# A change to a kernel

A Trainium2 kernel in raw Bass. Each change is traced through the code before it is run; then its result is given, and at the end why.

## The inputs

From the reference program:

~~~python
D_MODEL = 1024
BATCH = 1
SEQ = 512
DEPTH = 1
POOL_WIDTH = D_MODEL // 2
POOL_WINDOWS = (2, 4, 8, 16)
N_POOL_GROUPS = len(POOL_WINDOWS)
POOL_GROUP = POOL_WIDTH // N_POOL_GROUPS
HEAD_DIM = 64
N_HEADS = (D_MODEL // 2) // HEAD_DIM
N_KV = 2
HEADS_PER_KV = N_HEADS // N_KV
Q_WIDTH = N_HEADS * HEAD_DIM
KV_WIDTH = N_KV * HEAD_DIM
CMP_STRIDE = 16
CMP_BLOCK = 2 * CMP_STRIDE
CMP_HIDDEN = 4 * HEAD_DIM
SLC_BLOCK = 64
N_SELECT = 16
WINDOW = 512
Q_BLOCK = SLC_BLOCK
ALIBI_MAX = 8.0
MIX_SIZES = (POOL_WIDTH, Q_WIDTH, KV_WIDTH, KV_WIDTH, KV_WIDTH, KV_WIDTH, KV_WIDTH, KV_WIDTH, 3 * N_HEADS, 2 * D_MODEL)
MIX_IN = sum(MIX_SIZES)
V_SLOTS = (3, 5, 7)
D_FF = 2816
ALPHA = (2.0 * DEPTH) ** 0.25
BETA = (8.0 * DEPTH) ** -0.25
LN_EPS = 1e-5
NEG = -1e30
FORCE = 1e9
kernel_name = 'hybrid_pool_nsa_macaron_block'
~~~

The reference program's inputs, by name, type and shape:

~~~text
x: float32 [1, 512, 1024]
c: float32 [1, 1024]
ln_in_g: float32 [1024]
ln_in_b: float32 [1024]
w_ada: float32 [1, 1024, 9216]
b_ada: float32 [1, 9216]
ffn1_w_in: float32 [1, 1024, 5632]
ffn1_w_out: float32 [1, 2816, 1024]
ln1_g: float32 [1, 1024]
ln1_b: float32 [1, 1024]
w_mix_in: float32 [1, 1024, 3864]
pool_w: float32 [1, 4, 128, 128]
pool_scale: float32 [1, 512]
cmp_pos_k: float32 [1, 32, 64]
cmp_k_w1: float32 [1, 2048, 256]
cmp_k_w2: float32 [1, 256, 64]
cmp_pos_v: float32 [1, 32, 64]
cmp_v_w1: float32 [1, 2048, 256]
cmp_v_w2: float32 [1, 256, 64]
w_branch_a: float32 [1, 512, 1024]
w_branch_b: float32 [1, 512, 1024]
w_mix_out: float32 [1, 1024, 1024]
ln2_g: float32 [1, 1024]
ln2_b: float32 [1, 1024]
ffn2_w_in: float32 [1, 1024, 5632]
ffn2_w_out: float32 [1, 2816, 1024]
ln3_g: float32 [1, 1024]
ln3_b: float32 [1, 1024]
~~~

## The kernel

This version passes the check below. Parts that the changes do not touch are left out, as marked.

~~~python
import math
from contextlib import ExitStack
import numpy as np
import concourse.bass as bass
from concourse import mybir
F32 = mybir.dt.float32
F32R = mybir.dt.float32r
ALU = mybir.AluOpType
ACT = mybir.ActivationFunctionType
AX = mybir.AxisListType
P = 128
D = 1024
T = 512
KT = D // P
# ... lines 15 to 28 left out
ALPHA = 2.0 ** 0.25
# ... lines 30 to 45 left out
C_BADA, C_LNG, C_LNB, C_PSCALE, C_C = 0, 72, 104, 136, 140
N_COLS = 148
# ... lines 48 to 63 left out
ROW_BANK = {1: [7, 5], 2: [7, 1], 3: [7]}
# ... lines 65 to 81 left out
AHEAD = 2
WARM, WARM_SUMS, WARM_AGAIN = 9, 1, 2
X_LOADS = [(0, 2), (2, 4), (4, 6), (6, 7), (7, 8)]
X_LOAD_OF = [0, 0, 1, 1, 2, 2, 3, 4]
SQ_ACT = [2, 4, 6]
SQ_DVE = [m for m in range(KT) if m not in SQ_ACT]
# ... lines 88 to 101 left out
O_SCR = O_ACC + 3 * 4096
O_REGION = O_SCR + 4 * 2048
# ... lines 104 to 110 left out
def part(h):
    return slice(HALF * h, HALF * h + HALF)
# ... lines 113 to 119 left out
def build(nc, xT, cols, ada_w, ada1, ffn_in, ffn_out, mix_w, pool_w, branch_w, mixout_w,
          w1, w2, pos, ident_in, dist_in, cbias_in, cmask_in, icnt_in, out):
    with ExitStack() as ctx:
# ... lines 123 to 125 left out
        X = at("X", [P, KT, T], O_X)
# ... lines 127 to 134 left out
        scr = at("scr", [P, 4, T], O_SCR)
        hh = at("hh", [P, KT, T], O_ADARAW)
        hbuf = at("hbuf", [P, KT, T], O_REGION + 20480)
# ... lines 138 to 141 left out
        R = O_REGION
        cpad = at("cpad", [P, KT, 32], R + 86016)
# ... lines 144 to 182 left out
        colv = at("colv", [P, N_COLS], o + 1536)
        ada = at("ada", [P, 72], o + 2144)
        mod = at("mod", [P, 6, 8], o + 2432)
        cact = at("cact", [P, 8], o + 2624)
# ... lines 187 to 197 left out
        psum = ctx.enter_context(nc.psum_tensor("psum", [P, 8, T], F32))
        def bank(n, w=T):
            return psum[:, n, 0:w]
        def sem(name):
            return ctx.enter_context(nc.semaphore(name))
# ... lines 203 to 205 left out
        x_landed = [sem(f"x_landed{i}") for i in range(len(X_LOADS))]
# ... lines 207 to 211 left out
        cols_landed = sem("cols_landed")
# ... lines 213 to 219 left out
        c_tanh = sem("c_tanh")
# ... lines 221 to 227 left out
        dve_chain = sem("dve_chain")
        act_chain = sem("act_chain")
        s_added = sem("s_added")
        q_added = sem("q_added")
        sq_done = sem("sq_done")
        x_squared = sem("x_squared")
        x_squared_act = sem("x_squared_act")
        h0_made = sem("h0_made")
        h0_hi = sem("h0_hi")
        stats_ready = sem("stats_ready")
        stats_small = sem("stats_small")
        rows_ready = sem("rows_ready")
        rows_copied = sem("rows_copied")
        cpad_made = sem("cpad_made")
        x_summed = sem("x_summed")
        x_sums_taken = sem("x_sums_taken")
        x_stats = sem("x_stats")
        first_rows = sem("first_rows")
        first_rows_taken = sem("first_rows_taken")
        first_cols = sem("first_cols")
        first_mod = sem("first_mod")
        first_scale = sem("first_scale")
        last_columns = sem("last_columns")
        tokens_turned = sem("tokens_turned")
        shift_made = sem("shift_made")
        last_parts = sem("last_parts")
        tokens_act = sem("tokens_act")
        tokens_dve = sem("tokens_dve")
        turned_back = sem("turned_back")
        last_act = sem("last_act")
        last_dve = sem("last_dve")
        first_half_out = sem("first_half_out")
        last_squared = sem("last_squared")
        last_summed = sem("last_summed")
        last_mean = sem("last_mean")
        last_centre = sem("last_centre")
        last_turned = sem("last_turned")
        pool_centred = sem("pool_centred")
        pool_xhat = sem("pool_xhat")
        cmp_turned = sem("cmp_turned")
        cmp_hidden_T = sem("cmp_hidden_T")
        var_done = sem("var_done")
        std_done = sem("std_done")
        mod_ready = sem("mod_ready")
        scaled = sem("scaled")
        xhat_done = sem("xhat_done")
# ... lines 274 to 348 left out
        def _(sp):
# ... lines 350 to 409 left out
            for i, (a, z) in enumerate(X_LOADS):
                sp.dma_start(X[:, a:z, :], xT[:, a:z, :]).then_inc(x_landed[i], 16)
            sp.dma_start(colv[:, :], cols[:, :]).then_inc(cols_landed, 16)
            sp.dma_start(ident[:, :], ident_in[:, :]).then_inc(ident_landed, 16)
            for kind, i in FIRST_LOADS:
                if kind == "half":
                    cols_ = slice(512 * i, 512 * i + 512)
                    sp.dma_start(raw[:, 0, cols_], ffn_in[0, 0, 0, :, cols_]).then_inc(raw_landed[0] if i else half_landed, 16)
# ... lines 418 to 454 left out
                for q in range(2 * (i % 3), 2 * (i % 3) + 2):
                    ada_unit("mix", i // 3, q)
            for m in range(1, KT):
                p = B_MIXOUT + m
                panel(p, mixout_w[m, :, :], slot=p % 2)
            feed_forward(2)
            for i, m in enumerate(range(KT)):
                sp.wait_ge(first_half_out, i + 1)
                sp.dma_start(out[m, :, part(0)], X[:, m, part(0)]).then_inc(out_stored, 16)
            for i in range(KT // 2):
                sp.wait_ge(last_act, i + 1)
                sp.wait_ge(last_dve, i + 1)
                sp.dma_start(out[2 * i:2 * i + 2, :, part(1)].rearrange("m p t -> p m t"),
                             X[:, 2 * i:2 * i + 2, part(1)]).then_inc(out_stored, 16)
            sp.wait_ge(out_stored, 16 * (KT + KT // 2))
        @block.gpsimd
        def _(gp):
            gp.memset(ones[:, :], 1.0).then_inc(memset_done, 1)
            gp.memset(cpad[:, :, :], 0.0).then_inc(memset_done, 1)
            gp.memset(inv[:, 0:2], 0.5 / D)
            gp.memset(inv[:, 2:4], 1.0 / D).then_inc(memset_done, 1)
            def split(p, slot):
                gp.wait_ge(split_hi, p + 1)
                gp.tensor_tensor(w_lo[:, slot, :], raw[:, slot % 2, :], w_hi[:, slot, :].bitcast(F32),
                                 ALU.subtract).then_inc(split_done, 1)
            def half_panel(p, h):
                if h == 0:
                    gp.wait_ge(split_hi, p + 1)
                cols_ = slice(512 * h, 512 * h + 512)
                gp.tensor_tensor(w_lo[:, p % 4, cols_], raw[:, p % 2, cols_], w_hi[:, p % 4, cols_].bitcast(F32),
                                 ALU.subtract).then_inc(split_done if h else half_split, 1)
            def own_split(i):
                p = OWN_FROM + i
                gp.wait_ge(split_hi, p + 1)
                gp.tensor_tensor(late_lo[:, i, :], raw[:, p % 2, :], late_hi[:, i, :].bitcast(F32),
                                 ALU.subtract).then_inc(split_done, 1)
            def splits(start, end):
                head, tail = -(-start // 4), end // 4
                if head >= tail:
                    for p in range(start, end):
                        split(p, p % 4)
                    return
                for p in range(start, 4 * head):
                    split(p, p % 4)
                with gp.Fori(head, tail) as it:
# ... lines 500 to 503 left out
            def whole_h():
                gp.wait_ge(h_low_dve, low_ready(1, 1, 0)[1])
                gp.tensor_tensor(hh[:, 0, :], h_hi[:, 0, :].bitcast(F32), h_lo[:, 0, :].bitcast(F32), ALU.add)
                gp.wait_ge(split_hi, P_GATE + 1)
                gp.tensor_tensor(hh[:, 5, part(0)], h_hi[:, 5, part(0)].bitcast(F32), h_lo[:, 5, part(0)].bitcast(F32),
                                 ALU.add).then_inc(split_done, 1)
            def alibi(j, heads=(0, 1)):
                if j >= 2:
                    gp.wait_ge(shifted, 16 * (j - 1))
                if j == 1:
                    gp.wait_ge(v_turned, 2)
                for hd in heads:
                    gp.tensor_scalar(abias[j % 2][:, hd, :], dist[:, :], 2.0 ** -(HPG * hd + j + 1), None,
                                     ALU.mult).then_inc(bias_made, 1)
            def normalize(u):
                for t in range(TT - 1):
                    gp.wait_ge(scales_made, 3 * u + 1 + t // 2)
                    for hd in range(2):
                        n = 8 * u + 2 * t + hd
                        pr = Pr[:, u % 2, hd, P_OFF[t]:P_OFF[t] + P * (t + 1)]
                        gp.tensor_scalar(pr, pr, pscl[:, n:n + 1], None, ALU.mult).then_inc(probs_pool, 1)
            def low(L, h, m):
                gp.wait_ge(h_hi_done, 8 + 16 * (L - 1) + 8 * h + m + 1)
                gp.tensor_tensor(h_lo[:, m, part(h)], hh[:, m, part(h)], h_hi[:, m, part(h)].bitcast(F32),
                                 ALU.subtract).then_inc(h_low_pool, 1)
            for L, end in ((1, B_MIX), (2, B_FFN2)):
                if L == 1:
                    for h in range(2):
                        gp.wait_ge(split_hi if h else first_hi, 1)
                        cols_ = slice(512 * h, 512 * h + 512)
                        gp.tensor_tensor(w_lo[:, 0, cols_], raw[:, 0, cols_], w_hi[:, 0, cols_].bitcast(F32),
                                         ALU.subtract).then_inc(split_done if h else first_lo, 1)
                    gp.wait_ge(split_done, 1 + SPLITS_DVE)
                    splits(1 + SPLITS_DVE, end + 2)
                    half_panel(end + 2, 0)
                if L == 2:
# ... lines 540 to 542 left out
                    gp.wait_ge(mixc_landed, 16 * 5)
# ... lines 544 to 572 left out
            gp.wait_ge(rows_copied, 3)
            for m in LAST_POOL:
                gp.tensor_tensor(X[:, m, part(0)], X[:, m, part(0)], scr[:, 3, 0:HALF],
                                 ALU.subtract).then_inc(pool_centred, 1)
            gp.wait_ge(rows_copied, 4)
            for i, m in enumerate(LAST_POOL):
                gp.wait_ge(pool_centred, i + 1)
                gp.tensor_tensor(X[:, m, part(0)], X[:, m, part(0)], scr[:, 3, HALF:], ALU.mult).then_inc(pool_xhat, 1)
        @block.tensor
        def _(pe):
            def product(o_, wslot, kk, xh, xl, first, last, w=(w_hi, w_lo)):
                ws = slice(kk * P, (kk + 1) * P)
# ... lines 585 to 599 left out
            def first_modulation_rows(k):
                b = 6 + k % 2
                pe.wait_ge(ada0_landed[k], 16)
                if k == 0:
                    pe.wait_ge(cpad_made, 1)
                if k >= 2:
                    pe.wait_ge(first_mod, k - 1)
                for r in range(KT):
                    q = r % 4
                    ins = pe.matmul(psum[32 * q:32 * q + 32, b, 0:2 * P], cpad[:, r, :],
                                    ada_first[k][:, r, :], start=(r < 4), stop=(r >= 4))
                ins.then_inc(first_rows, 1)
            def first_modulation_cols(k):
                b = 6 + k % 2
                pe.wait_ge(first_rows_taken, k + 1)
                for i in range(2):
                    ins = pe.transpose(psum[:, b, 2 * P + P * i:3 * P + P * i], arow[:, k, P * i:P * i + P],
                                       ident[:, :])
                ins.then_inc(first_cols, 1)
            def first_norm():
                part_of = inv[:, 2:3].broadcast_to([P, 32])
                pe.wait_ge(memset_done, 3)
                for i, (a, z) in enumerate(X_LOADS):
                    pe.wait_ge(x_landed[i], 16)
                    for m in range(a, z):
                        q = 32 * (m % 2)
# ... lines 626 to 636 stand in the diff
                pe.wait_ge(ident_landed, 16)
                for t in range(TT):
                    pe.wait_ge(x_sums_taken, 1 + t // 2)
                    ins = pe.transpose(psum[:, 1, t * P:(t + 1) * P], sqsum[:, t * P:(t + 1) * P], ident[:, :])
                ins.then_inc(x_stats, 1)
            def first_norm_row(i):
                pe.wait_ge(stats_small, i + 1)
                for t in range(TT):
                    ins = pe.transpose(psum[:, 2 + i, t * P:(t + 1) * P],
                                       st[:, (0, 5)[i], t:t + 1].broadcast_to([P, P]), ident[:, :])
                ins.then_inc(rows_ready, 1)
            def first_half_row(i):
                pe.wait_ge(stats_small if i else last_centre, 7 if i else 1)
                for t in range(2):
                    ins = pe.transpose(psum[:, (5, 7)[i], HALF * i + P * t:HALF * i + P * t + P],
                                       st[:, (7, 6)[i], t:t + 1].broadcast_to([P, P]), ident[:, :])
                ins.then_inc(rows_ready, 1)
            def last_norm():
                def turn(t, m, b, col):
                    return pe.transpose(psum[:, b, col:col + P], X[:, m, t * P:(t + 1) * P], ident[:, :])
                pe.wait_ge(var_done, 2 * 3)
                for i in range(2):
                    for t in (2, 3):
                        ins = pe.transpose(psum[:, SUM_BANK, HALF * i + P * (t - 2):HALF * i + P * (t - 1)],
                                           scr[:, i, t * P:(t + 1) * P], ident[:, :])
# ... lines 662 to 678 left out
                for m in range(KT):
# ... lines 680 to 682 left out
                    if BACK_BANK[m] == ROW_BANK[3][0]:
                        pe.wait_ge(xhat_done, 40 + len(LAST_DVE))
# ... lines 685 to 688 left out
            def turned_sums(L, h):
                late = len(LATE[L])
                for i, added in enumerate((sum_half, q_half)):
                    pe.wait_ge(added, ZH0[L] + late * (h + 1))
                    for t in range(2):
                        to = HALF * i + P * t
                        ins = pe.transpose(psum[:, SUM_BANK, to:to + P], scr[:, i, HALF * h + P * t:HALF * h + P * t + P],
# ... lines 696 to 730 left out
            def feed_forward(n):
                base, cb = in_base(n), chunk_base(n)
                def chunk(it, c2, b, taken=None):
                    c = 2 * it + c2
                    need(pe, hidden_made, cb + c - 1 if taken is None else taken)
                    for gu in range(2):
                        panel_over_h(base + 2 * c + gu, 2 * c2 + gu, b + gu)
                if n == 1:
                    for i in range(FIRST * KT):
                        k, m = divmod(i, FIRST)
                        if i == 0:
                            pe.wait_ge(first_lo, 1)
                            pe.wait_ge(h_hi_done, 1)
                            for b in range(2):
                                ws = slice(b * P, b * P + P)
                                pe.matmul(bank(b), w_hi[:, 0, ws], h_hi[:, 0, :], start=True, stop=False)
                                pe.matmul(bank(b), w_lo[:, 0, ws], h_hi[:, 0, :], start=False, stop=False)
                            pe.wait_ge(h_split, 1)
                            for b in range(2):
                                pe.matmul(bank(b), w_hi[:, 0, b * P:b * P + P], h_lo[:, 0, :], start=False, stop=False)
                        if i < 2:
# ... lines 752 to 763 stand in the diff
                        if i % 8 == 7:
                            ins.then_inc(panels_used, 1)
                    chunk(1, 1, 6, 0)
                    chunk(2, 0, 0, cb + 1)
                    chunk(2, 1, 2, cb + 2)
                else:
                    group(2)
                    pe.wait_ge(xhat_done, 40)
                    for k in range(KT):
                        if k % 4 == 0:
                            pe.wait_ge(split_done, base + GROUP + k // 4 + 1)
                        for gu in range(2):
                            ins = product(bank(gu), k // 4, 2 * (k % 4) + gu, h_hi[:, k, :], h_lo[:, k, :],
                                          k == 0, k == KT - 1)
                        if k % 4 == 3:
                            ins.then_inc(panels_used, 1)
                    chunk(1, 1, 6, 0)
# ... lines 781 to 817 left out
                            if h == 1 and kk == kn - 1:
                                ins.then_inc(panels_used, 1)
                            elif k == FT - 1:
                                ins.then_inc(half_made, 1)
                            if h == 1 and n == 1:
                                beside(1, 0, k)
                            elif h == 1 and k == LAST_SUMS_AT:
                                turned_sums(3, 0)
                            elif h == 1 and k in (LAST_MEAN_AT, LAST_ROWS_AT):
                                first_half_row(int(k == LAST_ROWS_AT))
                            k += 1
                if n == 2:
                    last_norm()
            pe.wait_ge(memset_done, 1)
            def busy(n, b=7):
                for i in range(n):
                    pe.matmul(psum[:, b, 0:P], ones[:, :], ones[:, :], start=True, stop=True)
            busy(WARM)
# ... lines 836 to 843 stand in the diff
            first_modulation_rows(1)
            busy(WARM_AGAIN, 1)
            feed_forward(1)
            pidx = {name: B_MIX + i for i, name in enumerate(MIX)}
            def k8_panel(name):
                n = MIX8.index(name)
                if name in ("q1", "q2"):
                    pe.wait_ge(kv_blocks, 4 if name == "q1" else 8)
                elif n > KT:
                    pe.wait_ge(act_evac, n - 3)
                elif name == "u3":
                    pe.wait_ge(xhat_done, 24)
                p = pidx[name]
                panel_over_h(p, p % 4, MIX_BANK[name])
            def gate_columns():
                pe.wait_ge(split_done, P_GATE + 1)
                for k in range(KT):
                    q = 32 * (k % 4)
# ... lines 862 to 887 left out
            for kt in range(HID_T):
                ins = pe.transpose(psum[:, 3, P * kt:P * kt + P], scr[:, 0, P * kt:P * kt + P], ident[:, :])
# ... lines 890 to 914 left out
            def score(u, t):
# ... lines 916 to 934 left out
                for hd in range(2):
                    rows = slice(64 * hd, 64 * hd + 64)
# ... lines 937 to 986 left out
            def weigh(u):
                j, br = PAIR_UNITS[u]
                r = 32 * j
                halves = (slice(0, 64), slice(64, 128))
# ... lines 991 to 1088 left out
        def _(act):
            chain = [0]
            def link(ins):
                chain[0] += 1
                ins.then_inc(act_chain, 1)
                act.wait_ge(act_chain, chain[0])
# ... lines 1095 to 1119 left out
            def square(L, m):
# ... lines 1121 to 1123 left out
                to = scr[:, 2 + m % 2, :]
                if L == 2:
                    to = bank(SQ_BANK + m % 2) if m else scr[:, 1, :]
                act.activation(to, X[:, m, :], ACT.Square).then_inc(sq_done, 1)
# ... lines 1128 to 1131 left out
            def norm():
# ... lines 1133 to 1136 left out
                def first_split(h):
                    act.wait_ge(raw_landed[0] if h else half_landed, 16)
                    cols_ = slice(512 * h, 512 * h + 512)
                    act.activation(w_hi[:, 0, cols_], raw[:, 0, cols_], ACT.Copy).then_inc(split_hi if h else first_hi, 1)
                first_split(0)
                def make_h(m):
                    act.wait_ge(xhat_done, m)
                    act.wait_ge(first_mod, m + 1)
                    act.activation(hbuf[:, m, :], X[:, m, :], ACT.Identity,
                                   bias=mod[:, 1, m:m + 1], scale=mod[:, 0, m:m + 1]).then_inc(h_made, 1)
                def make_hi(m):
                    act.wait_ge(h_made, m)
                    act.activation(h_hi[:, m, :], hbuf[:, m, :], ACT.Copy).then_inc(h_hi_done, 1)
                act.wait_ge(scaled, 1)
                act.activation(scr[:, 2, :], bank(2), ACT.Copy).then_inc(rows_copied, 1)
                act.wait_ge(first_scale, 1)
                link(act.activation(mod[:, 5, 0:1], psum[:, 6, 1:2], ACT.Identity, bias=mod[:, 1, 0:1],
                                    scale=colv[:, C_LNB:C_LNB + 1]))
                act.activation(mod[:, 1, 0:1], psum[:, 6, 0:1], ACT.Identity,
                               bias=mod[:, 5, 0:1]).then_inc(first_mod, 1)
                act.wait_ge(first_mod, 1)
                for h in range(2):
                    act.wait_ge(h0_made, h + 1)
                    act.activation(h_hi[:, 0, part(h)], psum[:, 4 + h, part(h)], ACT.Identity,
                                   bias=mod[:, 1, 0:1]).then_inc(h_hi_done if h else h0_hi, 1)
                act.activation(scr[:, 3, :], bank(3), ACT.Copy).then_inc(rows_copied, 1)
# ... lines 1163 to 1165 left out
                for m in range(KT):
# ... lines 1167 to 1172 left out
                    if m + AHEAD < KT:
                        first_row(m + AHEAD)
                act.wait_ge(mod_ready, 1)
                for m in range(KT):
                    scale_x(0, m)
            def scale_x(L, m):
                act.wait_ge(xhat_done, (8, 24, 40)[L])
                act.activation(X[:, m, :], X[:, m, :], ACT.Identity,
                               bias=mod[:, 3, m:m + 1], scale=mod[:, 2, m:m + 1]).then_inc(x_scaled, 1)
            def square_half(L, i, h):
# ... lines 1183 to 1187 left out
                to = psum[:, ROW_BANK[L][h], 0:HALF] if m == KT - 1 else scr[:, 2 + m % 2, part(h)]
                act.activation(to, X[:, m, part(h)], ACT.Square).then_inc(sq_half, 1)
            def norm_halves(L):
# ... lines 1191 to 1196 left out
                def make_first(h):
                    act.wait_ge(xhat_done, 8 + 16 * (L - 1) + 8 * h + 1)
                    act.activation(h_hi[:, 0, part(h)], X[:, 0, part(h)], ACT.Identity,
                                   bias=mod[:, 1, 0:1], scale=mod[:, 0, 0:1]).then_inc(h_hi_done, 1)
                def make(h, m):
                    act.wait_ge(xhat_done, 8 + 16 * (L - 1) + 8 * h + m + 1)
                    to = psum[:, LOW_BANK[L], 0:HALF] if m in LOW_DVE[h] else hh[:, m, part(h)]
                    act.activation(to, X[:, m, part(h)], ACT.Identity,
                                   bias=mod[:, 1, m:m + 1], scale=mod[:, 0, m:m + 1]).then_inc(h_made, 1)
# ... lines 1206 to 1216 left out
                act.wait_ge(mod_ready, L + 1)
# ... lines 1218 to 1247 left out
            def last_norm():
                b0 = ROW_BANK[3][0]
                def first_half(m):
                    if m in LAST_POOL:
                        act.wait_ge(pool_xhat, LAST_POOL.index(m) + 1)
                    else:
                        act.wait_ge(xhat_done, 40 + LAST_DVE.index(m) + 1)
                    act.activation(X[:, m, part(0)], X[:, m, part(0)], ACT.Identity,
                                   bias=mod[:, 3, m:m + 1], scale=mod[:, 2, m:m + 1]).then_inc(first_half_out, 1)
                square_half(3, 0, 0)
                act.wait_ge(var_done, 2 * 3)
                act.activation(psum[:, b0, 10:12], psum[:, b0, 8:10], ACT.Sqrt).then_inc(std_done, 1)
                for i in range(2):
                    act.wait_ge(rows_ready, 2 * 3 + 1 + i)
                    act.activation(scr[:, 3, part(i)], psum[:, (5, 7)[i], part(i)], ACT.Copy).then_inc(rows_copied, 1)
                act.wait_ge(mod_ready, 4)
# ... lines 1264 to 1266 left out
                for t in (2, 3):
                    act.activation(scr[:, 2, P * (t - 2):P * (t - 1)], psum[:, 5, P * (t - 2):P * (t - 1)], ACT.Square,
# ... lines 1269 to 1279 left out
                def second_half(m):
                    act.wait_ge(turned_back, m + 1)
                    act.activation(X[:, m, part(1)], psum[:, BACK_BANK[m], 0:HALF], ACT.Identity,
                                   bias=mod[:, 3, m:m + 1], scale=mod[:, 2, m:m + 1]).then_inc(last_act, 1)
# ... lines 1284 to 1290 left out
            def feed_forward(n):
                base, cb = in_base(n), chunk_base(n)
                def chunk(it, c2, b=None):
                    c = 2 * it + c2
                    if not (isinstance(c, int) and c == 0):
                        act.wait_ge(hidden_made, cb + c)
                        act.activation(act_hi[:, c - 1, :] if isinstance(c, int) else
                                       act_hi[:, bass.ds(c - 1, 1), :].rearrange("p o t -> p (o t)"),
                                       scr[:, 1 - c2, :], ACT.Copy).then_inc(act_hi_done, 1)
# ... lines 1300 to 1303 left out
                    act.activation(scr[:, c2, :], bank(2 * c2 if b is None else b), ACT.Tanh,
# ... lines 1305 to 1317 left out
                    chunk(0, 0, 2)
                    split_before(base + 5)
                    chunk(0, 1, 4)
                    split_before(base + 6)
                    act.wait_ge(panels_used, base + 6)
                    chunk(1, 0, 0)
                p = base + 9
                split(p, p % 4, loads_of(p))
                act.wait_ge(panels_used, base + 7)
                chunk(1, 1, 6)
                split(p + 1, (p + 1) % 4, loads_of(p + 1))
                with act.Fori(2, FT // 2) as it:
                    chunk(it, 0)
                    chunk(it, 1)
                todo[0] = base + IN_PANELS + 3
                act.wait_ge(hidden_made, cb + FT)
                act.activation(act_hi[:, FT - 1, :], scr[:, (FT - 1) % 2, :], ACT.Copy).then_inc(act_hi_done, 1)
            act.preload_act_table(ACT.Tanh)
# ... lines 1336 to 1341 stand in the diff
            norm()
            feed_forward(1)
            act.preload_act_table(ACT.Sqrt)
            for m in range(LATE[1][0]):
                split_before(B_FFN1 + IN_PANELS + 3 * m + 3)
                square(1, m)
            split_before(B_MIX - 2)
            norm_halves(1)
            def taken(name):
                return B_MIX + MIX.index(name) + 1
            def take_u(g):
                act.activation(pads[:, g % 2, 16:528], bank(2 + g), ACT.Copy).then_inc(act_evac, 1)
            def pool_high(g):
                act.wait_ge(pool_delta, g + 2)
                act.activation(pool_hi[:, g, :], pads[:, 2 + g % 2, 16:528], ACT.Copy).then_inc(pool_hi_done, 1)
            def take_q(j):
                wait_used(taken(f"q{j}"))
                act.activation(qT[:, j, :], bank(MIX_BANK[f"q{j}"]), ACT.Copy, scale=HEAD ** -0.5).then_inc(act_evac, 1)
# ... lines 1360 to 1377 left out
            sq = scr[:, 1, 0:256]
            act.activation(sq, hb, ACT.Square).then_inc(cmp_sq, 1)
# ... lines 1380 to 1421 left out
            for g in range(4):
                act.wait_ge(pool_mixed, g + 1) if g < 3 else act.wait_ge(panels_used, taken("poolw"))
                act.activation(pool_hi[:, g, :], bank(4 + g), ACT.Copy,
                               scale=colv[:, C_PSCALE + g:C_PSCALE + g + 1]).then_inc(poolout_hi, 1)
# ... lines 1426 to 1475 left out
        def _(dve):
            chain = [0]
            def link(ins):
                chain[0] += 1
                ins.then_inc(dve_chain, 1)
                dve.wait_ge(dve_chain, chain[0])
            summed = [0]
            def sums(L, m):
# ... lines 1484 to 1489 left out
                total = bank(SUMS_BANK) if L == 2 else scr[:, 0, :]
                a = X[:, 0, :] if m == 1 else total
                to = scr[:, 0, :] if m == LATE[L][0] - 1 else total
                dve.tensor_tensor(to, a, X[:, m, :], ALU.add).then_inc(s_added, 1)
            def squares(L, m):
# ... lines 1495 to 1497 left out
                if L == 2:
                    dve.tensor_tensor(scr[:, 1, :], bank(SQ_BANK + m % 2), scr[:, 1, :], ALU.add).then_inc(q_added, 1)
                    return
                a = scr[:, 2, :] if m == 1 else scr[:, 1, :]
                dve.tensor_tensor(scr[:, 1, :], a, scr[:, 2 + m % 2, :], ALU.add).then_inc(q_added, 1)
# ... lines 1503 to 1511 left out
            def modulation(b, chunk, chunks):
                for q in range(4):
                    at_ = slice(32 * q, 32 * q + 32)
                    cols_ = slice(8 * chunk, 8 * (chunk + chunks))
                    ins = dve.tensor_tensor(ada[at_, cols_], psum[at_, b, q:32 * chunks:4],
                                            colv[at_, C_BADA + cols_.start:C_BADA + cols_.stop], ALU.add)
                ins.then_inc(ada_taken, 1)
            def norm_columns(L):
                g = colv[:, C_LNG + 8 * L:C_LNG + 8 * L + 8]
                b = colv[:, C_LNB + 8 * L:C_LNB + 8 * L + 8]
                if L < 3:
                    sh = ada[:, 24 * L:24 * L + 8]
                    sc = ada[:, 24 * L + 8:24 * L + 16]
                    link(dve.tensor_scalar(mod[:, 5, :], sc, 1.0, None, ALU.add))
                    dve.scalar_tensor_tensor(mod[:, 0, :], mod[:, 5, :], -0.5, g, ALU.mult, ALU.mult)
                    link(dve.tensor_tensor(mod[:, 1, :], mod[:, 5, :], b, ALU.mult))
                    dve.tensor_scalar(mod[:, 2, :], g, -0.5 * ALPHA, None, ALU.mult)
                    dve.tensor_scalar(mod[:, 3, :], b, ALPHA, None, ALU.mult)
                    dve.tensor_tensor(mod[:, 1, :], mod[:, 1, :], sh, ALU.add).then_inc(mod_ready, 1)
                else:
                    dve.tensor_scalar(mod[:, 2, :], g, -0.5, None, ALU.mult)
                    dve.tensor_scalar(mod[:, 3, :], b, 1.0, None, ALU.mult).then_inc(mod_ready, 1)
# ... lines 1534 to 1550 left out
            def late_part(L, i):
# ... lines 1552 to 1555 left out
                total = bank(SUMS_BANK) if L == 2 else scr[:, 0, :]
                dve.tensor_tensor(total, total, X[:, m, :], ALU.add).then_inc(s_added, 1)
            def late_tile(L, i, h):
# ... lines 1559 to 1566 left out
                dve.scalar_tensor_tensor(X[:, m, part(h)], psum[:, late_bank(L, i, h), part(h)], mod[:, 4, m:m + 1],
                                         X[:, m, part(h)], ALU.mult, ALU.add).then_inc(z_half, 1)
            def late_sum(L, i, h):
# ... lines 1570 to 1572 left out
                if L == 3:
                    dve.wait_ge(z_half, ZH0[L] + h + 1)
                    dve.tensor_tensor(scr[:, 0, part(h)], scr[:, 0, part(h)], X[:, m, part(h)],
                                      ALU.add).then_inc(sum_half, 1)
                    return
                dve.scalar_tensor_tensor(scr[:, 0, part(h)], psum[:, late_bank(L, i, h), part(h)], mod[:, 4, m:m + 1],
                                         scr[:, 0, part(h)], ALU.mult, ALU.add).then_inc(sum_half, 1)
            def late_square(L, i, h):
# ... lines 1581 to 1587 left out
                src = psum[:, ROW_BANK[L][h], 0:HALF] if m == KT - 1 else scr[:, 2 + m % 2, part(h)]
                dve.tensor_tensor(scr[:, 1, part(h)], src, scr[:, 1, part(h)], ALU.add).then_inc(q_half, 1)
            def variance(L, h):
                ts = slice(2 * h, 2 * h + 2)
# ... lines 1592 to 1606 left out
            def factor(L, h):
                ts = slice(2 * h, 2 * h + 2)
# ... lines 1609 to 1615 left out
            def normalize(L, h, m):
# ... lines 1617 to 1619 left out
                dve.tensor_tensor(X[:, m, part(h)], X[:, m, part(h)], psum[:, b, 0:HALF], ALU.subtract).then_inc(scaled, 1)
                dve.wait_ge(scaled, n)
                dve.tensor_tensor(X[:, m, part(h)], X[:, m, part(h)], psum[:, b, HALF:], ALU.mult).then_inc(xhat_done, 1)
            def first_h(L, h):
                dve.wait_ge(mod_ready, L + 1)
                dve.wait_ge(xhat_done, 8 + 16 * (L - 1) + 8 * h + 1)
                link(dve.tensor_scalar(psum[:, LOW_BANK[L] if h else SUM_BANK, 0:HALF], X[:, 0, part(h)],
                                       mod[:, 0, 0:1], mod[:, 1, 0:1], ALU.mult, ALU.add))
# ... lines 1628 to 1679 left out
            def last_norm():
# ... lines 1681 to 1685 left out
                dve.wait_ge(rows_copied, 3)
                for m in LAST_DVE:
                    dve.tensor_tensor(X[:, m, part(0)], X[:, m, part(0)], psum[:, 5, part(0)],
                                      ALU.subtract).then_inc(scaled, 1)
                dve.wait_ge(rows_copied, 4)
                for i, m in enumerate(LAST_DVE):
                    dve.wait_ge(scaled, 40 + i + 1)
                    dve.tensor_tensor(X[:, m, part(0)], X[:, m, part(0)], psum[:, 7, part(1)],
                                      ALU.mult).then_inc(xhat_done, 1)
                late_tile(3, 0, 1)
                ts = slice(2, 4)
# ... lines 1697 to 1730 left out
                def second_half(m):
                    dve.wait_ge(turned_back, m + 1)
                    dve.tensor_scalar(X[:, m, part(1)], psum[:, BACK_BANK[m], 0:HALF], mod[:, 2, m:m + 1],
                                      mod[:, 3, m:m + 1], ALU.mult, ALU.add).then_inc(last_dve, 1)
# ... lines 1735 to 1740 left out
            def ada_unit(phase, step, q):
# ... lines 1742 to 1744 left out
                if isinstance(step, int):
                    sc = cact[:, step:step + 1]
                else:
                    sc = cact[:, bass.ds(step, 1)]
# ... lines 1749 to 1753 left out
            def feed_forward(n):
                base, cb = in_base(n), chunk_base(n)
                def lo(c, b):
# ... lines 1757 to 1762 left out
                    dve.tensor_tensor(lo_, scr[:, b, :], hi.bitcast(F32), ALU.subtract).then_inc(act_split, 1)
                def chunk(it, c2, with_ada, b=None):
# ... lines 1765 to 1768 left out
                    b0 = 2 * c2 if b is None else b
                    dve.scalar_tensor_tensor(scr[:, c2, :], scr[:, c2, :], 1.0, bank(b0),
# ... lines 1771 to 1779 left out
                    dve.tensor_tensor(scr[:, c2, :], scr[:, c2, :], bank(b0 + 1), ALU.mult).then_inc(hidden_made, 1)
# ... lines 1781 to 1806 left out
            def residual(L, gate_chunk, factor, used):
# ... lines 1808 to 1810 left out
                for m in range(tiles):
                    if m >= 2:
                        squares(L, m - 1)
                    if m == 0:
                        dve.wait_ge(ada_cols, L)
                        modulation(mod_bank, gate_chunk, chunks)
                        dve.wait_ge(ada_taken, L)
                        link(dve.tensor_scalar(mod[:, 4, :], ada[:, 8 * gate_chunk:8 * gate_chunk + 8], factor,
                                               None, ALU.mult))
                    if m == 3:
                        dve.wait_ge(x_scaled, 8 * L)
                        norm_columns(L)
                    dve.wait_ge(panels_used, used(m))
                    dve.wait_ge(x_scaled, 8 * (L - 1) + m + 1)
                    dve.scalar_tensor_tensor(X[:, m, :], bank(y_bank + m % 2), mod[:, 4, m:m + 1], X[:, m, :],
                                             ALU.mult, ALU.add).then_inc(z_done, 1)
                    sums(L, m)
                    if L < 3 and 1 <= m <= len(LATE[L]):
                        late_part(L, m - 1)
                squares(L, tiles - 1)
# ... lines 1831 to 1844 stand in the diff
                                          ALU.mult, ALU.add))
# ... lines 1846 to 1851 stand in the diff
                dve.wait_ge(first_cols, k + 1)
                pair = psum[:, 6 + k % 2, 0:2]
                link(dve.tensor_reduce(pair, psum[:, 6 + k % 2, 2 * P:].rearrange("p (i q c) -> p i q c", i=2, c=32)
                                       [:, :, :, 0], AX.X, ALU.add))
                shift_, scale_ = pair[:, 0:1], pair[:, 1:2]
                if k == 0:
                    dve.scalar_tensor_tensor(mod[:, 0, 0:1], scale_, first_b[:, 0:1], mod[:, 4, 0:1],
                                             ALU.add, ALU.mult).then_inc(first_scale, 1)
                    return
                link(dve.scalar_tensor_tensor(mod[:, 5, k:k + 1], scale_, first_b[:, k:k + 1], b0[:, k:k + 1],
                                              ALU.add, ALU.mult))
                dve.scalar_tensor_tensor(mod[:, 0, k:k + 1], scale_, first_b[:, k:k + 1], mod[:, 4, k:k + 1],
                                         ALU.add, ALU.mult)
                dve.scalar_tensor_tensor(mod[:, 1, k:k + 1], shift_, colv[:, C_BADA + k:C_BADA + k + 1],
                                         mod[:, 5, k:k + 1], ALU.add, ALU.add).then_inc(first_mod, 1)
            def first_low(L, k):
                dve.wait_ge(h_hi_done, 8 * L + k + 1)
                dve.tensor_tensor(h_lo[:, k, :], hbuf[:, k, :], h_hi[:, k, :].bitcast(F32),
                                  ALU.subtract).then_inc(h_split, 1)
            def first_tile(m):
                if m == 0:
# ... lines 1873 to 1879 stand in the diff
                    dve.wait_ge(rows_ready, 2)
                    dve.wait_ge(scaled, 1)
                    dve.wait_ge(first_scale, 1)
                    for h in range(2):
                        dve.scalar_tensor_tensor(psum[:, 4 + h, part(h)], X[:, 0, part(h)], mod[:, 0, 0:1],
                                                 psum[:, 3, part(h)], ALU.mult, ALU.mult).then_inc(h0_made, 1)
                    for h in range(2):
                        dve.wait_ge(h_hi_done if h else h0_hi, 1)
                        ins = dve.scalar_tensor_tensor(h_lo[:, 0, part(h)], psum[:, 4 + h, part(h)], mod[:, 1, 0:1],
                                                       h_hi[:, 0, part(h)].bitcast(F32), ALU.add, ALU.subtract)
                    ins.then_inc(h_split, 1)
                else:
# ... lines 1892 to 1898 stand in the diff
                dve.tensor_tensor(w_lo[:, p % 4, :], raw[:, p % 2, :], w_hi[:, p % 4, :].bitcast(F32),
                                  ALU.subtract).then_inc(split_done, 1)
            first_norm()
            first_tile(0)
            first_tile(1)
            for m in range(1, KT):
                first_columns(m)
                if m + 1 < KT:
                    first_tile(m + 1)
                else:
                    first_xhat(0)
                first_low(0, m)
                for p in FIRST_SPLITS[m - 1]:
                    first_panel_low(p)
            feed_forward(1)
            ob1 = B_FFN1 + IN_PANELS
            residual(1, 2, 0.25, lambda m: ob1 + 3 * m + 3)
            norm_halves(1)
            def taken(name):
                return B_MIX + MIX.index(name) + 1
            dve.wait_ge(h_low_pool, low_ready(1, 1, 7)[1])
            for i in range(4):
                ins = dve.memset(pads[:, i, 0:16], 0.0)
            ins.then_inc(pool_delta, 1)
            dve.memset(Pc[:, :, :, N_CMP:CPAD], 0.0)
            dve.memset(blocks[:, 4 * 512:], 0.0)
            dve.wait_ge(const_landed, 16 * 3)
            for kv, name in enumerate(("kc", "vc")):
                dve.wait_ge(panels_used, B_MIX + GROUP)
                for half in range(2):
                    for r in range(2):
                        for g in range(GROUPS):
                            src = psum[64 * g:64 * g + 64, kv, r:T:2].rearrange("p (n i) -> p i n", i=8)
                            dst = blocks[64 * r:64 * r + 64, 0:4 * 512].rearrange("p (n i c) -> p n i c", n=4, c=64)\
                                [:, 2 * kv + half, :, 32 * g:32 * g + 32]
# ... lines 1934 to 1938 left out
            for g, w in enumerate(WINDOWS):
# ... lines 1940 to 1946 left out
                cur, oth = s, scr[:, 2:4, :].rearrange("p a t -> p (a t)")
# ... lines 1948 to 1965 left out
            sq = scr[:, 1, 0:256]
# ... lines 1967 to 1971 left out
            dve.scalar_tensor_tensor(scr[:, 0, 0:256], sq, 1.0, hb, ALU.add, ALU.mult).then_inc(cmp_act, 1)
# ... lines 1973 to 1976 left out
            for g in range(GROUPS):
                rows = slice(64 * g, 64 * g + 64)
# ... lines 1979 to 2015 left out
            def scales(u, part):
                j, br = PAIR_UNITS[u]
                ts = (slice(0, 2), slice(2, 3), slice(3, 4))[part]
                cs = slice(8 * u + 2 * ts.start, 8 * u + 2 * ts.stop)
# ... lines 2020 to 2057 left out
            for g in range(4):
                dve.wait_ge(poolout_hi, g + 1)
                dve.scalar_tensor_tensor(pool_lo[:, g, :], bank(4 + g), colv[:, C_PSCALE + g:C_PSCALE + g + 1],
# ... lines 2061 to 2132 left out
def _mixer_columns():
    q0, kv0, g0 = 512, 1024, 1792
    br0 = g0 + 24
# ... lines 2136 to 2140 left out
    at["gate"] = np.concatenate([np.arange(24) + g0, np.full(P - 24, -1)])
# ... lines 2142 to 2179 left out
    ins = {}
    for name in arrays:
        arrays[name] = np.ascontiguousarray(arrays[name])
        ins[name] = nc.dram_tensor(f"in_{name}", arrays[name].shape, F32, kind="ExternalInput").ap()
# ... lines 2184 to 2189 left out
~~~

## The check

Each version is built for the chip and then run in the instruction-level simulator with its race detector on. The run must end, and the outputs must be finite and agree with the reference within bounds. A version can fail by a data race, a semaphore race, a deadlock, NaN or inf, wrong values, a read of memory that it has not written, or a refusal by the build. The simulator fills memory that was never written with NaN and refuses most reads of bytes that still belong to an earlier tile.

## Change 1, to the kernel above

~~~diff
--- before.py
+++ after.py
@@ -626,11 +626,18 @@
                         pe.matmul(psum[q:q + 32, 0, :], part_of, X[:, m, :], start=(m < 2), stop=(m >= KT - 2))
                     for m in range(a, z):
                         q = 32 * (m % 2)
+                        if m == KT - 1:
+                            pe.wait_ge(x_squared, len(SQ_DVE))
+                            pe.wait_ge(x_squared_act, len(SQ_ACT) + 1)
+                            for h in range(2):
+                                ins = pe.matmul(psum[64 + 32 * h:96 + 32 * h, 0, part(h)], part_of, hbuf[:, m, part(h)],
+                                                start=False, stop=True)
+                            continue
                         if m in SQ_ACT:
                             pe.wait_ge(x_squared_act, SQ_ACT.index(m) + 1)
                         else:
                             pe.wait_ge(x_squared, SQ_DVE.index(m) + 1)
-                        ins = pe.matmul(psum[64 + q:96 + q, 0, :], part_of, hbuf[:, m, :],
+                        pe.matmul(psum[64 + q:96 + q, 0, :], part_of, hbuf[:, m, :],
                                         start=(m < 2), stop=(m >= KT - 2))
                 ins.then_inc(x_summed, 1)
             def first_norm_columns():
@@ -752,12 +759,14 @@
                             continue
                         if m == (0 if k else 2) and k + 1 < KT:
                             first_modulation_cols(k + 1)
-                        if m == (0 if k else 4) and k + AHEAD < KT:
+                        if m == (2 if k else 5) and k + AHEAD < KT:
                             first_modulation_rows(k + AHEAD)
                         if m == 0:
                             pe.wait_ge(h_split, k + 1)
-                        if i in (2, 3):
-                            pe.wait_ge(rows_copied, i - 1)
+                        if i == 2:
+                            pe.wait_ge(scaled, 2)
+                        if i == 3:
+                            pe.wait_ge(xhat_done, 1)
                         if i == 4 or i % 8 == 0:
                             pe.wait_ge(split_done, base + i // 8 + 1)
                         ins = product(bank(m), (i // 8) % 4, i % 8, h_hi[:, k, :], h_lo[:, k, :], k == 0, k == KT - 1)
@@ -836,8 +845,8 @@
             first_norm()
             busy(WARM_SUMS)
             first_norm_columns()
+            first_norm_row(0)
             first_modulation_rows(0)
-            first_norm_row(0)
             first_modulation_cols(0)
             first_norm_row(1)
             busy(2, 1)
@@ -1336,6 +1345,8 @@
             for m in SQ_ACT:
                 act.wait_ge(x_landed[X_LOAD_OF[m]], 16)
                 act.activation(hbuf[:, m, :], X[:, m, :], ACT.Square).then_inc(x_squared_act, 1)
+            act.wait_ge(x_landed[X_LOAD_OF[KT - 1]], 16)
+            act.activation(hbuf[:, KT - 1, part(1)], X[:, KT - 1, part(1)], ACT.Square).then_inc(x_squared_act, 1)
             act.wait_ge(cols_landed, 16)
             act.activation(cact[:, :], colv[:, C_C:C_C + 8], ACT.Tanh, scale=0.5).then_inc(c_tanh, 1)
             act.preload_act_table(ACT.Sqrt)
@@ -1831,14 +1842,10 @@
             g0, b0 = colv[:, C_LNG:C_LNG + 8], colv[:, C_LNB:C_LNB + 8]
             def x_square(m):
                 dve.wait_ge(x_landed[X_LOAD_OF[m]], 16)
-                dve.tensor_tensor(hbuf[:, m, :], X[:, m, :], X[:, m, :], ALU.mult).then_inc(x_squared, 1)
+                cols_ = part(0) if m == KT - 1 else slice(0, T)
+                dve.tensor_tensor(hbuf[:, m, cols_], X[:, m, cols_], X[:, m, cols_], ALU.mult).then_inc(x_squared, 1)
             for m in SQ_DVE:
                 x_square(m)
-            dve.wait_ge(c_tanh, 1)
-            link(dve.scalar_tensor_tensor(cact[:, :], cact[:, :], 1.0, colv[:, C_C:C_C + 8], ALU.add, ALU.mult))
-            link(dve.tensor_scalar(cact[:, :], cact[:, :], 0.5, None, ALU.mult))
-            dve.wait_ge(memset_done, 2)
-            dve.tensor_copy(cpad[:, :, 0:1], cact[:, :].rearrange("p (r o) -> p r o", o=1)).then_inc(cpad_made, 1)
             link(dve.tensor_scalar(first_b[:, :], colv[:, C_BADA + 8:C_BADA + 16], 1.0, None, ALU.add))
             dve.tensor_scalar(mod[:, 4, :], g0, -0.5, None, ALU.mult)
             link(dve.scalar_tensor_tensor(mod[:, 1, 0:1], first_b[:, 0:1], b0[:, 0:1], colv[:, C_BADA:C_BADA + 1],
@@ -1846,6 +1853,11 @@
             dve.wait_ge(x_summed, 1)
             for h in range(2):
                 dve.tensor_copy(sqsum[:, part(h)], psum[:, 0, part(h)]).then_inc(x_sums_taken, 1)
+            dve.wait_ge(c_tanh, 1)
+            link(dve.scalar_tensor_tensor(cact[:, :], cact[:, :], 1.0, colv[:, C_C:C_C + 8], ALU.add, ALU.mult))
+            link(dve.tensor_scalar(cact[:, :], cact[:, :], 0.5, None, ALU.mult))
+            dve.wait_ge(memset_done, 2)
+            dve.tensor_copy(cpad[:, :, 0:1], cact[:, :].rearrange("p (r o) -> p r o", o=1)).then_inc(cpad_made, 1)
             dve.tensor_scalar(mod[:, 2, :], g0, -0.5 * ALPHA, None, ALU.mult)
             dve.tensor_scalar(mod[:, 3, :], b0, ALPHA, None, ALU.mult).then_inc(mod_ready, 1)
             def first_columns(k):
@@ -1873,7 +1885,7 @@
                     dve.wait_ge(rows_ready, 1)
                 else:
                     dve.wait_ge(rows_copied, 2)
-                dve.tensor_tensor(X[:, m, :], X[:, m, :], scr[:, 2, :] if m else bank(2),
+                dve.tensor_tensor(X[:, m, :], X[:, m, :], scr[:, 2, :] if m > 1 else bank(2),
                                   ALU.subtract).then_inc(scaled, 1)
                 if m == 0:
                     first_columns(0)
@@ -1892,7 +1904,8 @@
                     first_xhat(m)
             def first_xhat(m):
                 dve.wait_ge(scaled, m + 1)
-                dve.tensor_tensor(X[:, m, :], X[:, m, :], scr[:, 3, :], ALU.mult).then_inc(xhat_done, 1)
+                dve.tensor_tensor(X[:, m, :], X[:, m, :], bank(3) if m == 1 else scr[:, 3, :],
+                                  ALU.mult).then_inc(xhat_done, 1)
             def first_panel_low(p):
                 dve.wait_ge(split_done, p)
                 dve.wait_ge(split_hi, p + 1)
~~~

### Trace

1. Inventory, in diff order.
 - PE `first_norm`: the square sum of tile 7 becomes two half-width matmuls, into bank 0 partitions 64:96 columns 0:256 and partitions 96:128 columns 256:512. It waits on `x_squared` 5 and `x_squared_act` 4.
 - PE `feed_forward(1)`: `first_modulation_rows(k + AHEAD)` moves from m = 4 to 5 (k = 0) and from m = 0 to 2 (k > 0). The guards for banks 2 and 3 change from `rows_copied` 1, 2 to `scaled` 2 and `xhat_done` 1.
 - PE prologue: `first_norm_row(0)` moves ahead of `first_modulation_rows(0)`.
 - ACT: one more Square, on `X[:, 7, part(1)]` into `hbuf[:, 7, part(1)]`.
 - DVE: `x_square(7)` covers only `part(0)`. The `c_tanh` wait with the `cact` and `cpad` work moves from before the `first_b` line to after the `x_sums_taken` copies.
 - DVE `first_tile`/`first_xhat`: tile 1 reads `bank(2)` and `bank(3)` instead of `scr`.

2. Counts for the split square. `SQ_ACT = [2, 4, 6]`, so `SQ_DVE = [0, 1, 3, 5, 7]`. DVE raises `x_squared` to 5, and ACT raises `x_squared_act` to 3 and then to 4. PE waits on exactly 5 and `len(SQ_ACT) + 1` = 4, so both are reachable. The two writers of `hbuf[:, 7]` touch disjoint halves.

3. Do the sums stay right? Quadrant 2 is started by m = 0 and quadrant 3 by m = 1. Tile 7 half 0 adds into quadrant 2, and half 1 adds into quadrant 3, both with `start=False`. For m = 6 `stop=True` is set on quadrant 2 before the half-0 add. The Trainium skill's PSUM page says the last flag has no observable effect, so the bits stay set and the matmul adds. Each token's square total over the two quadrants is unchanged, provided that the left-out statistics code adds both, as the even/odd split already demands.

4. Is `x_summed` on the right instruction? In the last trip `ins` is the h = 1 matmul of m = 7, the last one issued. Matmuls complete in program order, so the increment covers them all. The new ACT read of `X[:, 7, part(1)]` precedes DVE's later overwrite through `x_squared_act` 4, then `x_summed`, then the DVE wait. That is ordered.

5. Bank 2 at i = 2. Its readers are the DVE subtraction of tile 0, the ACT copy (`rows_copied` 1) and now the DVE subtraction of tile 1, which increments `scaled` to 2. Does `scaled` 2 cover the ACT copy? Tile 1 still runs `dve.wait_ge(rows_copied, 2)` first, so both ACT copies are complete before it reads. No two engines meet in bank 2.

6. Bank 3 at i = 3. The first `first_xhat` call is for m = 1, since tile 0 is done last through `first_xhat(0)`. So `xhat_done` 1 is the read of `bank(3)`. It too lies behind `rows_copied` 2. Neither new guard needs later PE work: DVE reaches tile 1 after `h_split` 1, which PE has already passed.

7. Moved modulation rows. `rows(2)` is now at k = 0, m = 5, and waits for `first_mod` 1. `rows(3)` is at k = 1, m = 2, behind `h_split` 2. `h_split` 2 needs `h_hi_done` 2. In the ACT loop `first_row(m + AHEAD)` closes each trip, so h_hi for tile 1 appears to need `first_row(2)` at most, whose rows were issued at k = 0. A middle trip, k = 4, issues `rows(6)` after `h_split` 5, which needs `rows(5)` at most, issued at k = 3. The last is k = 5 with `rows(7)`. The ACT lines in 1163 to 1172 are left out, including the place of `first_split(1)`, which the wait at i = 4 now puts ahead of `rows(2)`. That cannot be closed fully.

8. `first_norm_row(0)` waits for `stats_small` 1, then `rows(0)` waits for `cpad_made`. DVE makes `cpad` after the `x_sums_taken` copies, and the statistics come later. `x_stats` needs only those copies and the identity. The statistics lines are left out, but no printed line makes the first statistic depend on `rows(0)`.

9. The moved DVE block took a wait with it. What did `dve.wait_ge(c_tanh, 1)` protect? ACT runs `act.wait_ge(cols_landed, 16)` before the Tanh that increments `c_tanh`, so that wait also told DVE that `colv` had arrived. After the change the order on DVE is: `x_square` for 0, 1, 3, 5, 7, then at once
 `link(dve.tensor_scalar(first_b[:, :], colv[:, C_BADA + 8:C_BADA + 16], 1.0, ...))`,
 then `mod[:, 4, :]` from `g0`, which is `colv[:, C_LNG:...]`, then `mod[:, 1, 0:1]` from `first_b`, `b0` and `colv`. All stand before `wait_ge(x_summed, 1)` and before the moved `c_tanh` wait.

10. Does another wait order these reads? DVE's latest wait is on `x_landed[4]`, for tile 7. The `colv` load is issued by SP after the X loads: `sp.dma_start(colv[:, :], cols[:, :]).then_inc(cols_landed, 16)`. A landed earlier DMA says nothing of a later one, and the DMA page states that even one queue gives no completion order; only the full semaphore count does. `link` waits only on DVE's own `dve_chain`. Even `x_summed` would not help, because ACT's `cols_landed` wait comes after its four squares. The diff is contiguous from `x_square(m)` to the `first_b` line, so no unseen wait sits between them. A `cols_landed` wait earlier on DVE would have to sit in left-out lines, and nothing printed suggests one.

11. What shows first? The DMA write of `colv` and the DVE read of `colv` have no ordering edge on any schedule, so the race detector has grounds whatever the timing. If the load lands late, the read would also meet unwritten bytes. The load is small and queued right behind X, so either timing is possible.

12. Weighing. The split square, the bank 2 and 3 guards and the row moves hold on the printed lines, with a small remainder in unseen ACT lines. The lost cover for `colv` is structural and comes early in the run. The forecast is a data race between the `colv` load and DVE's `first_b` and `mod` reads. An unwritten read is the second possibility.

Verdict before the run: it fails with a data race (chance of passing: 6 in 100).

### Result

The version failed with a data race.

~~~text
RaceCondition: Single-core race (core 0)
READ(colv_111) without proper synchronization with prior op WRITE(colv_111) that updates cols_landed to 16, but this READ only waited on cols_landed >= 0. The prior op is SDMA packets on HWDGE queue of SP (qSPDynamicHW) engines 0,1,2,3,4,5,6,7,8,9,10,11,12,13,14,15 (#5 on engine 0).
Prior Instruction I-133 :  SP DMACopy out=[dt.float32@colv_111_set:[[148, 128], [1, 148]]] in=[dt.float32@in_cols_set:[[148, 128], [1, 148]]] queue=qSPDynamicHW mode=Copy oob_is_err=True cce_op=AluOpType.bypass single_packet=False ant_dge_precooked=True  update:S[cols_landed]+=16
Current Instruction I-6954 : DVE TensorScalarPtr out=[dt.float32@first_b_74_set:[[8, 128], [1, 8]]] in=[dt.float32@colv_111_set+8:[[148, 128], [1, 8]], 1] op0=AluOpType.add reverse0=False op1=AluOpType.bypass reverse1=False apply_transpose=False is_tensor_scalar_addr=False is_scalar_tensor_tensor=False is_tensor_tensor_scan=False negate_second_output=False  update:S[dve_chain]++1
~~~

## Trying a fix

Steps 9 and 10 found this fault: I-133 writes `colv` and raises `cols_landed` to 16, while I-6954, the `first_b` read, waited only on 0. DVE needs its own wait for 16 there; it covers the following `g0` and `b0` reads without moving the `cpad` work back.

~~~diff
--- before.py
+++ after.py
@@ -1847,4 +1847,5 @@
             for m in SQ_DVE:
                 x_square(m)
+            dve.wait_ge(cols_landed, 16)
             link(dve.tensor_scalar(first_b[:, :], colv[:, C_BADA + 8:C_BADA + 16], 1.0, None, ALU.add))
             dve.tensor_scalar(mod[:, 4, :], g0, -0.5, None, ALU.mult)
~~~

The full count of 16 orders the `colv` load before every later DVE read of it. SP issues that load without any wait on DVE work in the printed lines, so no cycle is likely. The remaining risk is a second fault that this race hid: the split square's two half-width matmuls, the new guards on banks 2 and 3, or the moved modulation rows against left-out ACT lines. These looked sound in the trace, so a pass is more likely than not. Chance of passing: 83 in 100.

The patched version stopped with an error in the simulator.

~~~text
RuntimeError: I-1283: start=False matmul into psum outside an open accumulation group in that PSUM bank (none started, already stopped, or the data belongs to another group): missing start=True?
~~~

### A second try, on top of the first

The `colv` race no longer shows; the first try left a fault it hid. The message rejects I-1283, a `start=False` matmul with no open group in its bank. The message names no tile, but the likely one is the h = 0 matmul of tile 7: with `KT` 8, m = 6 writes partitions 64:96 of bank 0 with `stop=True`, then tile 7 adds columns 0:256 there. Step 3 accepted that add on the chip's bits, but the simulator also tracks groups. The two half-width matmuls set it off. A repair must keep tile 7 out of the closed quadrant. One full-width matmul into 96:128, open since m = 1, does so and closes all its columns. Squaring stays split between DVE and ACT.

~~~diff
--- before.py
+++ after.py
@@ -630,7 +630,5 @@
                             pe.wait_ge(x_squared, len(SQ_DVE))
                             pe.wait_ge(x_squared_act, len(SQ_ACT) + 1)
-                            for h in range(2):
-                                ins = pe.matmul(psum[64 + 32 * h:96 + 32 * h, 0, part(h)], part_of, hbuf[:, m, part(h)],
-                                                start=False, stop=True)
+                            ins = pe.matmul(psum[64 + q:96 + q, 0, :], part_of, hbuf[:, m, :], start=False, stop=True)
                             continue
                         if m in SQ_ACT:
~~~

For m = 7, `q` is 32, so the matmul adds to the group begun by m = 1 and still open after m = 5, and stops it over all 512 columns. Its waits for 5 and 4 cover both halves of `hbuf`, and `ins` still names the last matmul before `x_summed`. Totals are unchanged. A further fault may hide in the new guards or moved rows, whose left-out ACT lines cannot be checked, but the printed order supports a pass. Chance of passing: 87 in 100.

The patched version passed the check.

The pass shows that `colv` is now ordered and that the reported group fault is gone, so the likely tile 7 matmul is borne out. "The two half-width matmuls set it off" is too wide: by the printed code only the h = 0 matmul met a closed group, since quadrant 3 was still open for h = 1. It was not run on a chip. The patch cures both faults and gives up tile 7's split over two quadrants; its squaring stays split. "A repair must keep tile 7 out of the closed quadrant" is too strong: leaving quadrant 2 open at m = 6 might also have served.

## Why change 1 failed

Two rules decide the case. The DMA page of the Trainium skill gives the first: only the full semaphore count shows that a DMA has landed, and DMAs on one queue are not ordered in completion. Before the change, DVE's `c_tanh` wait stood ahead of the `first_b` line and carried ACT's own `cols_landed` wait with it.

The second is the simulator's, for matmuls issued as these are: one with `start=False` needs a group still open in the bank and quadrant where it writes, and `stop=True` closes that group. Before the change each quadrant of the square sums got its stop from its own last full-width matmul, m = 6 or m = 7, and nothing was added after it.

A chip is exposed to the first fault: DVE may read `colv` before its bytes arrive, giving wrong modulation values. How often is not run. The second would not show there, since by the PSUM page the last flag has no observable effect.

The trace in hindsight. Step 9 decided the race, by asking what the moved `c_tanh` wait had also covered; step 10 closed the other routes: `x_landed[4]`, `link`, `x_summed`. Its remark that nothing printed suggests an earlier DVE wait rested on left-out lines; the message's `cols_landed >= 0` settles it. Step 3 saw that m = 6 stops quadrant 2 before tile 7 adds to it, and weighed this by the chip's bits alone; the check also follows the groups, so the second fault stood behind the first. Step 12 was therefore wrong to count the split square among the parts that hold. Steps 7 and 8 left doubts on unseen ACT and statistics lines. The patched version keeps those moves and passed, so they caused no deadlock in the simulator. The unwritten read of step 11 was not reported.

To carry over. When a block with a semaphore wait is moved down past other reads or writes on the same engine, list every buffer which that wait covered through the signalling engine's own earlier waits, DMA-loaded buffers included, and check that each access to them that is now ahead of it is still ordered in some other way. When a `start=False` matmul is sent to another PSUM quadrant, check also that no earlier `stop=True` has closed the group there: the simulator refuses what the chip's bits would allow.
